# A change to a kernel

A Trainium2 kernel in raw Bass. Each change is traced through the code before it is run; then its result is given, and at the end why.

## The inputs

From the reference program:

~~~python
D_MODEL = 1024
BATCH = 1
SEQ = 256
DEPTH = 2
CHUNK = 64
Q_BLOCK = 128
EPS = 1e-6
N_A_LAYERS = DEPTH // 2
N_B_LAYERS = DEPTH - N_A_LAYERS
A_HEADS = 6
A_HEAD_DIM = 128
A_WIDTH = A_HEADS * A_HEAD_DIM
CONV_K = 4
B_HEADS = 6
QK_NOPE = 128
QK_ROPE = 64
V_HEAD = 128
Q_LORA = 256
KV_LORA = 256
B_WIDTH = B_HEADS * V_HEAD
ROPE_THETA = 10000.0
N_MEM = 256
MEM_HEADS = 4
MEM_HEAD_DIM = 64
MEM_WIDTH = MEM_HEADS * MEM_HEAD_DIM
D_FF = 2816
MIX_WIDTH = A_WIDTH + MEM_WIDTH
A_IN = 4 * A_WIDTH + 2 * A_HEADS + MEM_WIDTH
B_IN = Q_LORA + MEM_WIDTH
DEPTH_2 = 1
SSM_EXPAND = 2
SSM_D_INNER = SSM_EXPAND * D_MODEL
SSM_HEAD_DIM = 64
SSM_HEADS = SSM_D_INNER // SSM_HEAD_DIM
SSM_GROUPS = 8
SSM_HEADS_PER_GROUP = SSM_HEADS // SSM_GROUPS
SSM_STATE = 128
SSM_CONV = 4
SSM_CHUNK = 128
SSM_CONV_DIM = SSM_D_INNER + 2 * SSM_GROUPS * SSM_STATE
ATT_HEADS = 8
ATT_HEAD_DIM = 128
ATT_WIDTH = ATT_HEADS * ATT_HEAD_DIM
MOBA_BLOCK = 256
MOBA_TOPK = 3
N_BRANCHES = 2
LN_EPS = 1e-5
def setup_inputs(seed=0):
    out = dict(first_inputs(seed))
    for name, value in second_inputs(seed + 1).items():
        if name != "x":
            out[name + "_2"] = value
    for name, value in third_inputs(seed + 2).items():
        if name != "x":
            out[name + "_3"] = value
    return out
def setup_inputs(seed=0):
    import zlib
    import numpy as np
    out = dict(_drawn_inputs(seed))
    spreads = {}
    factors = {'mem_norm': 7.171,
     'b_q_norm': 6.995,
     'kv_in_norm': 4.39,
     'kv_lat_norm': 4.418,
     'ffn_norm_3': 6.903,
     'mix_norm_3': 22.776,
     'b_scale_3': 3.243}
    for name, (base, spread) in spreads.items():
        noise = np.random.default_rng([zlib.crc32(name.encode()), seed]).standard_normal(out[name].shape)
        drawn = base * np.exp(spread * noise) if base else spread * noise
        out[name] = __import__('jax').numpy.asarray(drawn.astype(out[name].dtype))
    for name, factor in factors.items():
        out[name] = (out[name] * factor).astype(out[name].dtype)
    return out
~~~

## The kernel

This version passes the check below. Parts that the changes do not touch are left out, as marked.

~~~python
from contextlib import ExitStack, contextmanager
import numpy as np
import concourse.bass as bass
from concourse import mybir
F32 = mybir.dt.float32
F32R = mybir.dt.float32r
I32 = mybir.dt.int32
ALU = mybir.AluOpType
ACT = mybir.ActivationFunctionType
AX_X = mybir.AxisListType.X
P = 128
D = 1024
T = 256
NT = T // P
DC = D // P
# ... lines 16 to 19 left out
SLOTS = 5
LEAD = 3
EPS, LN_EPS, RMS_EPS = 1e-6, 1e-5, 1e-5
ALPHA = 2.0 ** 0.25
CH = 64
NH = 6
DK = 128
MEM = 256
MH, MD = 4, 64
ROPE = 64
LAT = 256
GRP = 8
HPG = 4
SH = GRP * HPG
# ... lines 34 to 38 left out
CONSTS = {}
# ... lines 40 to 43 left out
    CONSTS[_name] = (_at, _at + _cols)
# ... lines 45 to 67 left out
    put("epsilon", np.tile(np.array([EPS, 1e-5]), (P, 1)))
# ... lines 69 to 72 left out
class Count:
    def __init__(self, sem):
        self.sem, self.base, self.sent = sem, 0, 0
    def __call__(self, n):
        return self.sem, self.base + n
    def up(self, by=1):
        self.sent += by
        return self.sem, by
class Core:
    def __init__(self, nc, ctx, A):
        self.nc, self.ctx, self.A = nc, ctx, A
        self.semaphores, self.named = {}, 0
        self.block = None
        self.wl = self.sb("weights_lo", [P, SLOTS, SLOT], F32R)
        self.raw = nc.alloc_sbuf_tensor_at("weights_raw", [P, SLOTS, SLOT], F32, offset=nc.sbuf_base - SLOTS * SLOT * 4)
        self.wh = self.sb("weights_hi", [P, SLOTS, SLOT], F32R)
        self.const = self.sb("const", [P, CONST_COLS])
        self.x = self.sb("x", [P, NT, D])
        self.h = self.sb("h", [P, DC, T])
        self.hi = self.sb("input_hi", [P, DC, T], F32R)
        self.lo = self.sb("input_lo", [P, DC, T], F32R)
        self.acc = ctx.enter_context(nc.psum_tensor("acc", [P, 4, 512], F32))
        self.work = ctx.enter_context(nc.psum_tensor("work", [P, 4, 512], F32))
        self.root, self.rstd = self.sb("root", [P, 2 * NT]), self.sb("inverse_root", [P, T + NT])
        self.half = self.sb("half_inverse_root", [P, NT])
# ... lines 98 to 100 left out
        self.rounded = ctx.enter_context(nc.semaphore("weights_rounded"))
        self.split = ctx.enter_context(nc.semaphore("weights_split"))
        self.used = ctx.enter_context(nc.semaphore("weights_used"))
        self.banks = self.count_of("output_bank_complete")
        self.quarters, self.added = self.lasting("quarters_complete"), self.lasting("residual_added")
        self.feeds = self.norms = self.row_feeds = 0
        self.turned, self.fed_hi, self.fed = (self.lasting("input_" + s) for s in ("turned", "rounded", "split"))
        self.squared, self.rooted, self.inverse, self.spread, self.summed, self.ready = (
            self.lasting("input_" + s) for s in ("squared", "rooted", "inverse", "diagonal", "row_summed", "row_ready"))
# ... lines 110 to 115 stand in the diff
    def lasting(self, name):
        return Count(self.ctx.enter_context(self.nc.semaphore(name)))
    def sb(self, name, shape, dt=F32):
        return self.ctx.enter_context(self.fresh(name, shape, dt))
    def fresh(self, name, shape, dt):
        self.named += 1
        return self.nc.sbuf_tensor(f"{name}_{self.named}", shape, dt)
    def c(self, name):
        a, b = CONSTS[name]
        return self.const[:, a:b]
    def count_of(self, name):
        if name not in self.semaphores:
            self.semaphores[name] = Count(self.ctx.enter_context(self.nc.semaphore(name)))
        return self.semaphores[name]
# ... lines 130 to 134 left out
    def stage(self, items=0, join=False):
        first = self.taken
# ... lines 137 to 148 left out
    def rows(self, w, r0, kc):
        self.items.append(([(slice(0, w.shape[1]), w[r0:r0 + kc * P, :].rearrange("(k p) n -> p k n", p=P))], kc, w.shape[1], None))
    def halves(self, gate, up, g0, u0, k0, gain):
        parts = [(slice(j * FSTEP, (j + 1) * FSTEP), w[k0 * P:(k0 + 4) * P, c0:c0 + FSTEP].rearrange("(k p) n -> p k n", p=P))
                 for j, (w, c0) in enumerate(((gate, g0), (up, u0)))]
        self.items.append((parts, 4, 2 * FSTEP, None if gain is None else (gain, k0)))
    def raw_item(self, n):
        _, kc, cols, _ = self.items[n]
        return self.raw[:, n % SLOTS, 0:kc * cols]
# ... lines 158 to 165 stand in the diff
            parts, kc, _, _ = self.items[n]
            landed = self.landed[n % SLOTS]
            for cols, src in parts:
                sp.dma_start(self.raw_item(n).rearrange("p (k n) -> p k n", k=kc)[:, :, cols], src).then_inc(*landed.up(16))
            self.landing.append(landed.sent)
            self.issued += 1
    def round_weights(self, act, upto):
        upto = min(upto, self.taken + LEAD)
        while self.n_rounded < min(len(self.items), upto):
# ... lines 175 to 177 left out
            act.wait_ge(self.landed[n % SLOTS].sem, self.landing[n])
            if gain is None:
                last = self.nc.scalar.activation(self.wh[:, n % SLOTS, 0:kc * cols], raw, ACT.Copy)
            else:
                g = self.g[gain[0]]
                for k in range(kc):
                    last = self.nc.scalar.activation(hi[:, k, :], raw[:, k * cols:(k + 1) * cols], ACT.Copy,
                                                     scale=g[:, gain[1] + k:gain[1] + k + 1])
            last.then_inc(self.rounded, 1)
            self.n_rounded += 1
    def split_weights(self, dve, upto):
        upto = min(upto, self.taken + LEAD)
        while self.n_split < min(len(self.items), upto):
            n = self.n_split
            _, kc, cols, gain = self.items[n]
            raw, hi, lo = self.raw_item(n), self.item(n)[0], self.item(n)[1]
            dve.wait_ge(self.rounded, n + 1)
# ... lines 195 to 203 left out
            last.then_inc(self.split, 1)
            self.n_split += 1
    def arrived(self, pe, n):
        pe.wait_ge(self.split, n + 1)
    def project(self, pe, n, out, pair, before=None):
        wh, wl = self.item(n)
        hi, lo = pair
# ... lines 211 to 213 left out
        if before is None:
            order = [(m, k) for m in range(parts) for k in range(kc)]
        else:
            order = [(m, k) for k0 in range(0, kc, 4) for m in range(parts) for k in range(k0, min(k0 + 4, kc))]
# ... lines 218 to 227 left out
    def accumulate(self, pe, n, pair, first, last_item):
        wh, wl = self.item(n)
        hi, lo = pair
        kc = wh.shape[1]
        self.arrived(pe, n)
        order = [(m, k) for m in range(DC) for k in range(kc)] if last_item else \
# ... lines 234 to 245 left out
        wh, wl = self.item(n)
        hi, lo = pair
# ... lines 248 to 258 left out
        wh, wl = self.item(n)
        hi, lo = pair
# ... lines 261 to 272 left out
        wh, wl = self.item(n)
        hi, lo = pair
        t, half = q
        kc, ts, cols = wh.shape[1], slice(t * P, (t + 1) * P), slice(half * 512, (half + 1) * 512)
# ... lines 277 to 284 left out
        order = tail.order
# ... lines 286 to 306 left out
        t, half = q
# ... lines 308 to 317 left out
BY_TOKENS = ((0, 0), (0, 1), (1, 0), (1, 1))
BY_HALVES = ((0, 0), (1, 0), (0, 1), (1, 1))
class Feed:
    def __init__(self, K, src, order, gain=None, norm=False, row=False):
        self.K, self.src, self.order, self.gain, self.norm, self.row = K, src, order, gain, norm, row
        self.turns_left = 4
    def begin(self, ready, late=False):
        K = self.K
        self.late = late
        self.ready = ready
        self.n, K.feeds = K.feeds, K.feeds + 1
# ... lines 329 to 336 left out
        K = self.K
        t, half = self.order[i]
# ... lines 339 to 343 left out
            last = K.nc.tensor.transpose(self.bank(i)[:, c * P:(c + 1) * P], self.src[:, t, at:at + P], K.c("ident"))
# ... lines 345 to 347 left out
        K, nc = self.K, self.K.nc
        t, half = self.order[i]
        act.wait_ge(*K.turned(4 * self.n + i + 1))
        ts = slice(t * P, (t + 1) * P)
# ... lines 352 to 361 left out
        K, nc = self.K, self.K.nc
        t, half = self.order[i]
        dve.wait_ge(*K.fed_hi(4 * self.n + i + 1))
        ts = slice(t * P, (t + 1) * P)
# ... lines 366 to 376 left out
        K, nc = self.K, self.K.nc
# ... lines 378 to 388 left out
        K, nc = self.K, self.K.nc
# ... lines 390 to 395 left out
            nc.vector.tensor_tensor(K.diag[:, :, :], K.c("ident").unsqueeze(1).to_broadcast([P, NT, P]),
                                    self.rcol.unsqueeze(2).to_broadcast([P, NT, P]), ALU.mult).then_inc(*K.spread.up())
# ... lines 398 to 403 left out
        K = self.K
# ... lines 405 to 408 left out
        K = self.K
# ... lines 410 to 433 left out
        self.K, self.feed, self.order = K, feed, feed.order
    def begin(self):
        K = self.K
        self.at, self.quarter_at = K.added.sent, K.quarters.sent
        at = self.at
        self.feed.begin(lambda i: K.added(at + i + 1))
# ... lines 440 to 444 left out
        K, feed = self.K, self.feed
# ... lines 446 to 453 left out
        K, feed = self.K, self.feed
# ... lines 455 to 465 left out
class NormTail:
    early = False
    order = BY_TOKENS
    def __init__(self, K, feed, gain, bias=None, first_tokens=False):
        self.K, self.feed, self.rows = K, feed, [v for v in (gain, bias) if v is not None]
# ... lines 471 to 473 left out
    def begin(self):
        K = self.K
        self.at, self.quarter_at = K.added.sent, K.quarters.sent
        self.normed_at, self.centred_at = K.normed.sent, K.centred.sent
        self.rooted, self.step = (K.count_of("residual_" + s) for s in ("rooted", "step"))
        if self.feed:
            self.feed.begin(lambda i: K.normed(self.normed_at + i + 1), late=True)
    def sync_part(self, sp):
        K = self.K
# ... lines 483 to 485 left out
        for i, row in enumerate(self.rows):
# ... lines 487 to 489 left out
        K, nc, feed = self.K, self.K.nc, self.feed
# ... lines 491 to 502 left out
    def vector_part(self, dve, last_item, alpha, scale_of):
        K, nc, feed = self.K, self.K.nc, self.feed
# ... lines 505 to 535 left out
        def split(t):
            if feed:
                feed.split_quarter(dve, 2 * t)
                feed.split_quarter(dve, 2 * t + 1)
# ... lines 540 to 554 left out
class Input:
    def __init__(self, K, src, chunks=DC, pair=None):
        self.K, self.src, self.chunks = K, src, chunks
        self.hi, self.lo = pair or (K.hi, K.lo)
        self.before = 0
        self.rounded, self.split = K.count_of("source_rounded"), K.count_of("source_split")
    def round_chunk(self, act, c):
        if c == 0:
            self.before = self.rounded.sent
        self.K.nc.scalar.activation(self.hi[:, c % DC, :], self.src[:, c, :], ACT.Copy).then_inc(*self.rounded.up())
    def split_chunk(self, dve, c):
        dve.wait_ge(*self.rounded(self.before + c + 1))
        self.K.nc.vector.tensor_tensor(self.lo[:, c % DC, :], self.src[:, c, :], self.hi[:, c % DC, :].bitcast(F32),
                                       ALU.subtract).then_inc(*self.split.up())
# ... lines 569 to 574 left out
    def before_chunk(self, pe, k):
        pe.wait_ge(*self.split(k + 1))
# ... lines 577 to 582 left out
def plan_ffn(K, gate, up, g0, u0, down, gain):
# ... lines 584 to 588 left out
    K.rows(down, (NF - 1) * FSTEP, 2)
def plan_rows(K, w):
    for r in range(0, w.shape[0], 2 * P):
        K.rows(w, r, 2)
# ... lines 593 to 604 stand in the diff
    groups = [([name], v.rearrange("(c p) -> c p", p=P)) for name, v in vectors]
    for names, v in ((["ffn1_0", "ffn1_1"], A["ffn1_norm"]), (["mix_0", "mix_1"], A["mix_norm"]),
                     (["ffn2_0", "ffn2_1"], A["ffn2_norm"]), (["mix3_0", "mix3_1"], A["mix_norm_3"]),
                     (["ffn3_00", "ffn3_01", "ffn3_10", "ffn3_11"], A["ffn_norm_3"].rearrange("a b d -> (a b) d")),
                     ([f"conv_a{k}" for k in range(4)], A["a_conv"][0]), ([f"conv_s{k}" for k in range(4)], A["conv_w_2"])):
        groups.append((names, v.rearrange("n (c p) -> (n c) p", p=P)))
    K.g, pieces, at = {}, [], 0
    for names, v in groups:
# ... lines 613 to 616 left out
        while done < n:
            k = min(n - done, P - (at + done) % P)
            pieces.append(((at + done) // P, (at + done) % P, k, v[done:done + k, :]))
# ... lines 620 to 690 stand in the diff
                                                ("squared", "summed", "rooted", "inverse", "normed"))
    sq = K.h if squares is None else squares
    with ExitStack() as e, K.stage() as (block, _):
        wide_root = e.enter_context(K.fresh("wide_root", [P, 2, T], F32))
        @block.sync
        def _(sp):
            K.load_weights(sp)
        @block.scalar
        def _(act):
            for c in range(0, chunks, 2):
                nc.scalar.activation(sq[:, c:c + 2, :], src[:, c:c + 2, :], ACT.Square).then_inc(*squared.up())
            act.wait_ge(*summed(1))
            nc.scalar.activation(wide_root[:, 0, :], K.acc[:, 0, 0:T], ACT.Sqrt, bias=K.c("epsilon")[:, 0:1],
                                 scale=1.0 / (chunks * P)).then_inc(*rooted.up())
        @block.tensor
        def _(pe):
            for c in range(chunks):
                pe.wait_ge(*squared(c // 2 + 1))
                last = nc.tensor.matmul(K.acc[:, 0, 0:T], K.c("ones"), sq[:, c, :], start=(c == 0), stop=(c == chunks - 1))
            last.then_inc(*summed.up())
        @block.vector
        def _(dve):
            dve.wait_ge(*rooted(1))
            nc.vector.reciprocal(wide_root[:, 1, :], wide_root[:, 0, :]).then_inc(*inverse.up())
            dve.wait_ge(*inverse(1))
            for c in range(chunks):
                nc.vector.scalar_tensor_tensor(out=dst[:, c, :], in0=src[:, c, :], scalar=gain[:, c:c + 1],
                                               in1=wide_root[:, 1, :], op0=ALU.mult, op1=ALU.mult).then_inc(*normed.up())
def ffn(K, feed, tail, alpha=1.0, join=True):
    nc, norm = K.nc, feed.norm
# ... lines 721 to 723 left out
    with ExitStack() as e:
# ... lines 725 to 728 left out
        with K.stage(3 * NF, join=join) as (block, n0):
# ... lines 730 to 735 left out
            two = lambda bank: bank.rearrange("p (m t) -> p m t", m=2)
            @block.sync
            def _(sp):
                tail.sync_part(sp)
                K.load_weights(sp)
            @block.tensor
            def _(pe):
                def part(bank, n, c0, w0, before=None):
                    wh, wl = K.item(n)
# ... lines 745 to 836 left out
def project_out(K, src, chunks, tail, alpha=1.0, inp=None):
    nc, passed = K.nc, inp
    inp = inp or Input(K, src, chunks=chunks)
    items = chunks // 2
    with ExitStack() as e, K.stage(items, join=passed is not None) as (block, n0):
# ... lines 842 to 845 left out
        def _(sp):
            if not passed:
                tail.sync_part(sp)
            K.load_weights(sp)
# ... lines 850 to 865 left out
        def _(act):
            inp.scalar_part(act)
            K.round_weights(act, n0 + LEAD)
            for i in range(items):
                K.round_weights(act, n0 + i + 1 + LEAD)
                for c in range(DC + 2 * i, min(DC + 2 * i + 2, chunks)):
                    act.wait_ge(K.used, n0 + i + 1)
                    inp.round_chunk(act, c)
            tail.scalar_part(act)
# ... lines 875 to 885 left out
def project_features(K, src, chunks, dst, pair=None):
    nc = K.nc
    added = K.count_of("output_added")
    inp = Input(K, src, chunks=chunks, pair=pair)
    items = chunks // 2
    with K.stage(items) as (block, n0):
        @block.sync
        def _(sp):
            K.load_weights(sp)
        @block.tensor
        def _(pe):
            for i in range(items):
                inp.before_chunk(pe, 2 * i + 1)
                c = 2 * i % DC
                K.accumulate(pe, n0 + i, (inp.hi[:, c:c + 2, :], inp.lo[:, c:c + 2, :]), i == 0, i == items - 1)
        @block.scalar
        def _(act):
            inp.scalar_part(act)
            K.round_weights(act, n0 + LEAD)
            for i in range(items):
                K.round_weights(act, n0 + i + 1 + LEAD)
                for c in range(DC + 2 * i, min(DC + 2 * i + 2, chunks)):
                    act.wait_ge(K.used, n0 + i + 1)
                    inp.round_chunk(act, c)
# ... lines 910 to 925 left out
    with K.stage(join=True) as (block, _):
        @block.sync
        def _(sp):
            for t in range(NT):
                sp.wait_ge(*K.normed(tail.normed_at + 2 * t + 2))
                sp.dma_start(out[0, t * P:(t + 1) * P, :], K.x[:, t, :]).then_inc(*stored.up(16))
            sp.wait_ge(*stored(16 * NT))
def project_jobs(K, jobs, inp=None, norm=False, scale=None, chunks_of=None, gated=None):
    nc = K.nc
    passed, scaled, multiplied = (K.count_of("projection_" + s) for s in ("passed_on", "scaled", "multiplied"))
    with ExitStack() as e:
        tmp = e.enter_context(K.fresh("projection", [P, 2, 2, T], F32)) if norm else None
        with K.stage(len(jobs), join=isinstance(inp, Feed)) as (block, n0):
# ... lines 939 to 941 left out
            def _(sp):
                K.load_weights(sp)
# ... lines 944 to 1006 left out
def project_tokens(K, dst_of, sizes, norm=False, func=ACT.Copy):
    nc = K.nc
    passed = K.count_of("projection_passed_on")
    with K.stage(len(sizes)) as (block, n0):
        @block.sync
        def _(sp):
            K.load_weights(sp)
# ... lines 1014 to 1039 left out
        def _(dve):
            K.split_weights(dve, n0 + len(sizes) + LEAD)
def project_conv(K, dst, taps, inp, norm=False, bias=None):
    nc = K.nc
    zeroed, raw, tap, silued = (K.count_of("conv_" + s) for s in ("zeroed", "raw_ready", "tap_added", "silued"))
    items = dst.shape[1] // 2
# ... lines 1046 to 1048 left out
        with K.stage(items, join=isinstance(inp, Feed)) as (block, n0):
            bank = lambda i: K.work[:, i % 4, :].rearrange("p (m t) -> p m t", m=2)
            @block.sync
            def _(sp):
                K.load_weights(sp)
            @block.tensor
            def _(pe):
                for i in range(items):
                    if i >= 4:
                        pe.wait_ge(*raw(i - 3))
                    K.project(pe, n0 + i, K.work[:, i % 4, :], (K.hi, K.lo),
                              (lambda k: inp.before_chunk(pe, k)) if inp and i == 0 else None)
                    if i == 0 and inp:
                        inp.sum_row(pe)
# ... lines 1063 to 1116 left out
def attend(K, heads, terms, v_of, out_of, scale, mask=None, width=P):
    nc = K.nc
    scored, scaled, maxed, negated, exped, inverse, normed, turned, turned_copied, mixed, copied = (
        K.count_of("attention_" + s) for s in ("scored", "scaled", "maxed", "negated", "exped", "inverse",
                                             "normed", "turned", "turned_copied", "mixed", "copied"))
# ... lines 1122 to 1126 left out
        rows = lambda h: slice(64 * (h % 2), 64 * (h % 2) + 64) if width == 64 else slice(0, P)
        with K.stage() as (block, _):
            @block.sync
            def _(sp):
                K.load_weights(sp)
# ... lines 1132 to 1219 left out
        def _(dve):
            for n, op in enumerate(ops):
                if n:
                    dve.wait_ge(*step(n))
                op().then_inc(*step.up())
def group_norm(K, src, groups, per, scale_width, eps, combine, scratch=None, squares=None):
    nc = K.nc
    squared, summed, rooted, inverse, spread, rowed, done = (K.count_of("group_norm_" + s) for s in (
        "squared", "summed", "rooted", "inverse", "diagonals", "rows_ready", "done"))
    pairs, columns = groups // 2, groups * NT
    with ExitStack() as e:
        sq = squares if squares is not None else e.enter_context(K.fresh("squares", [P, 2, 2 * per, T], F32))
        diag = scratch if scratch is not None else e.enter_context(K.fresh("diagonals", [P, 2, 2 * NT, P], F32))
        col = e.enter_context(K.fresh("norm_columns", [P, 2, columns], F32))
        bank = lambda g: K.work[:, g % 4, :].rearrange("p (a t) -> p a t", a=2)
        steps = len(combine(0, bank(0)))
        with K.stage() as (block, _):
            @block.sync
            def _(sp):
                K.load_weights(sp)
# ... lines 1240 to 1251 left out
            def _(pe):
                for g in range(pairs):
                    pe.wait_ge(*squared(g + 1))
                    for a in range(2):
                        for t in range(NT):
                            at = (2 * g + a) * NT + t
# ... lines 1258 to 1268 left out
            def _(dve):
# ... lines 1270 to 1280 left out
                for g in range(pairs):
# ... lines 1282 to 1284 left out
                    for op in combine(2 * g, bank(g)):
                        op().then_inc(*done.up())
                        dve.wait_ge(*done(done.sent))
def softplus(K, dst, z, e, u, l):
    nc = K.nc
    v, s = K.count_of("softplus_vector"), K.count_of("softplus_scalar")
    with K.stage() as (block, _):
        @block.vector
        def _(dve):
# ... lines 1294 to 1296 left out
            nc.vector.tensor_tensor(e, e, l, ALU.subtract).then_inc(*v.up())
# ... lines 1298 to 1301 left out
            nc.vector.tensor_copy(dst, l).then_inc(*v.up())
            dve.wait_ge(*v(5))
            nc.vector.tensor_tensor(z, e, z, ALU.subtract).then_inc(*v.up())
            dve.wait_ge(*s(2))
            nc.vector.tensor_tensor(dst, dst, l, ALU.add).then_inc(*v.up())
            dve.wait_ge(*v(7))
            nc.vector.reciprocal(e, u).then_inc(*v.up())
# ... lines 1309 to 1311 left out
            nc.vector.tensor_tensor(dst, dst, z, ALU.add).then_inc(*v.up())
        @block.scalar
        def _(act):
            act.wait_ge(*v(3))
            nc.scalar.activation(e, e, ACT.Exp).then_inc(*s.up())
            act.wait_ge(*v(6))
            nc.scalar.activation(l, u, ACT.Ln).then_inc(*s.up())
def delta_mixer(K, inp):
    nc, A = K.nc, K.A
    N = NH * NT
    with ExitStack() as e:
        def sb(name, shape):
            return e.enter_context(K.fresh(name, shape, F32))
        qkv = sb("qkv", [P, 3 * NH, T])
        gate = sb("gate", [P, NH, T])
        qm = sb("q_mem", [P, 2, T])
# ... lines 1328 to 1335 stand in the diff
        vtok = sb("v_tokens", [P, N, P])
        small = sb("delta_small", [P, 16, N])
        al = sb("a_log_bias", [P, 2, NH])
# ... lines 1339 to 1353 left out
        def row(col):
            return col.unsqueeze(2).to_broadcast([P, N, P])
        turned, copied = K.count_of("transposed"), K.count_of("copied")
        small_turned, small_copied = K.count_of("small_transposed"), K.count_of("small_copied")
        loaded, gated = K.count_of("inputs_loaded"), K.count_of("gates_ready")
        with K.stage() as (block, _):
            @block.sync
            def _(sp):
                sp.dma_start(al[:, 0, :], A["a_A_log"][0:1, :].to_broadcast([P, NH])).then_inc(*loaded.up(16))
                sp.dma_start(al[:, 1, :], A["a_dt_bias"][0:1, :].to_broadcast([P, NH])).then_inc(*loaded.up(16))
                K.load_weights(sp)
            @block.tensor
            def _(pe):
# ... lines 1367 to 1370 left out
                for b in range(6):
                    if b >= 4:
                        pe.wait_ge(*copied(b - 3))
                    for j in range(4):
                        hh, t = 2 * (b % 3) + j // 2, j % 2
                        src = qkv[:, (NH if b < 3 else 2 * NH) + hh, t * P:(t + 1) * P]
                        last = nc.tensor.transpose(K.work[:, b % 4, j * P:(j + 1) * P], src, K.c("ident"))
                    last.then_inc(*turned.up())
            @block.vector
            def _(dve):
# ... lines 1381 to 1388 left out
                for b in range(6):
                    dst = (ktok if b < 3 else vtok)[:, 4 * (b % 3):4 * (b % 3) + 4, :]
# ... lines 1391 to 1393 left out
            def _(act):
                act.wait_ge(*loaded(32))
                act.wait_ge(*small_copied(1))
                nc.scalar.activation(h_t(beta), ba[:, :, 0:NH].rearrange("p t h -> p h t"), ACT.Sigmoid)
                nc.scalar.activation(al[:, 0, :], al[:, 0, :], ACT.Exp).then_inc(*gated.up())
# ... lines 1399 to 1493 left out
            def _(sp):
                K.load_weights(sp)
# ... lines 1496 to 1551 left out
            def _(act):
                for q in range(G, STEPS):
                    act.wait_ge(*first(q + 1))
                    if q >= 2 * G:
                        act.wait_ge(*second(q - 2 * G + 1))
                    nc.scalar.activation(Y[:, parts(q), :].rearrange("p n i -> p (n i)"), first_bank(q), ACT.Copy)\
                        .then_inc(*taken.up())
# ... lines 1559 to 1561 left out
            def _(dve):
                v = vec
                nc.vector.tensor_tensor(kb[:, :, :], ktok[:, :, :], row(kbs), ALU.mult).then_inc(*v.up())
                nc.vector.tensor_tensor(ktok[:, :, :], ktok[:, :, :], row(ekd), ALU.mult).then_inc(*v.up())
                nc.vector.tensor_tensor(qT, qT, heads(E[:, :, :]), ALU.mult).then_inc(*v.up())
                dve.wait_ge(*prod(1))
                nc.vector.tensor_copy(U[:, :, :].rearrange("p n i -> p (n i)"), K.acc[:, 0:3, :].rearrange("p b i -> p (b i)"))\
                    .then_inc(*v.up())
# ... lines 1570 to 1581 left out
            def _(act):
                act.wait_ge(*prod(2))
                nc.scalar.activation(WT[:, :, :].rearrange("p n i -> p (n i)"), K.work[:, 0:3, :].rearrange("p b i -> p (b i)"),
                                     ACT.Copy).then_inc(*exps.up())
# ... lines 1586 to 1667 left out
        def _(pe):
            for j in range(m):
                last = nc.tensor.matmul(K.acc[0:ROPE, j // 2, (j % 2) * T:(j % 2 + 1) * T], K.c("swap")[0:ROPE, :],
                                        x[:, j, :], start=True, stop=True)
            last.then_inc(*swapped.up())
        @block.vector
        def _(dve):
            dve.wait_ge(*swapped(1))
            s3 = K.acc[0:ROPE, :, :].rearrange("p b i -> p (b i)")[:, 0:m * T].rearrange("p (m t) -> p m t", m=m)
            nc.vector.tensor_tensor(tmp, s3, sin.unsqueeze(1).to_broadcast([ROPE, m, T]), ALU.mult).then_inc(*step.up())
            nc.vector.tensor_tensor(x, x, cos.unsqueeze(1).to_broadcast([ROPE, m, T]), ALU.mult).then_inc(*step.up())
            dve.wait_ge(*step(2))
            nc.vector.tensor_tensor(x, x, tmp, ALU.add).then_inc(*step.up())
# ... lines 1681 to 1692 left out
            def _(sp):
                sp.dma_start(pos[:, :], A["positions"][0:1, :].to_broadcast([ROPE, T])).then_inc(*loaded.up(16))
                K.load_weights(sp)
# ... lines 1696 to 1719 left out
            def _(act):
                act.wait_ge(*v(9))
                nc.scalar.activation(sin, ang[:, :], ACT.Sin).then_inc(*s.up())
                nc.scalar.activation(cos, ang[:, :], ACT.Sin, scale=0.5).then_inc(*s.up())
# ... lines 1724 to 1739 left out
            def _(sp):
                K.load_weights(sp)
# ... lines 1742 to 1766 left out
            def _(dve):
                inp.vector_part(dve)
                K.split_weights(dve, n0 + LEAD)
                K.split_weights(dve, n0 + NH // 2 + LEAD)
# ... lines 1771 to 1797 left out
            def _(sp):
                K.load_weights(sp)
# ... lines 1800 to 1820 left out
            def _(dve):
                inp.vector_part(dve)
                K.split_weights(dve, n0 + LEAD)
                K.split_weights(dve, n0 + 2 + LEAD)
# ... lines 1825 to 1844 left out
def hybrid_attention(K, feed, dtT):
    nc, bg = K.nc, K.g["b_gate"]
    with ExitStack() as e:
# ... lines 1848 to 1857 left out
        with K.stage(21, join=True) as (block, n0):
            VI, QI, GI, DI, OI = n0, n0 + 4, n0 + 12, n0 + 16, n0 + 17
            work = lambda i: K.work[:, i % 4, :].rearrange("p (m t) -> p m t", m=2)
            @block.sync
            def _(sp):
                K.load_weights(sp)
# ... lines 1864 to 2092 left out
                def silu(i):
                    act.wait_ge(*tap(6 * i + 6))
                    c = 2 * pair_of(i)
                    nc.scalar.activation(xbc[:, c:c + 2, :], summed_taps[:, i % 2, :, :], ACT.Silu).then_inc(*silued.up())
# ... lines 2097 to 2206 left out
def hybrid_gates(K, xbc, xlo, before, tail):
# ... lines 2208 to 2212 left out
    with ExitStack() as e:
# ... lines 2214 to 2218 left out
        with K.stage(20, join=True) as (block, n0):
            lo_done, mixed_done = lo_ready(0)[1], mixed(0)[1]
            GI, OI = n0 + 8, n0 + 12
            pairs = lambda v, b: v[:, 2 * b:2 * b + 2, :].rearrange("p c t -> p (c t)")
            @block.sync
            def _(sp):
                sp.wait_ge(*before)
                tail.sync_part(sp)
                K.load_weights(sp)
# ... lines 2228 to 2531 left out
def gating_mixer(K, x_in, tail):
    nc, A = K.nc, K.A
    with ExitStack() as e:
# ... lines 2535 to 2545 left out
        with K.stage() as (block, _):
            @block.sync
            def _(sp):
                sp.dma_start(ws[:, :, :], A["a_w_s_3"][0].rearrange("h t s -> t h s")).then_inc(*loaded.up(16))
                sp.dma_start(bs[:, :, :].rearrange("p h t -> p (h t)"),
                             A["a_b_s_3"].rearrange("a h t -> a (h t)").to_broadcast([P, GH * P])).then_inc(*loaded.up(16))
                K.load_weights(sp)
# ... lines 2553 to 2571 left out
            def _(act):
# ... lines 2573 to 2577 left out
                nc.scalar.activation(col[:, 1, :], col[:, 0, :], ACT.Sqrt, bias=K.c("epsilon")[:, 0:1],
                                     scale=1.0 / (2 * D)).then_inc(*rooted.up())
            @block.vector
            def _(dve):
# ... lines 2582 to 2592 left out
                dve.wait_ge(*loaded(32))
# ... lines 2594 to 2608 left out
def pool_mixer(K, x_in, tail):
    nc, A = K.nc, K.A
    PAD = 16
    with ExitStack() as e:
# ... lines 2613 to 2617 left out
            def _(dve):
                for m in (a, b, c):
                    nc.vector.memset(m[:, :, 0:PAD], 0.0).then_inc(*ready.up())
# ... lines 2621 to 2623 left out
        ops, src = [], a
        for n, dst in enumerate((b, c, b, c)):
            ops.append(lambda n=n, dst=dst, src=src: nc.vector.tensor_tensor(
                dst[:, 2 * n:, PAD:], src[:, 2 * n:, PAD:], src[:, 2 * n:, PAD - 2 ** n:PAD + T - 2 ** n], ALU.add))
            src = dst
# ... lines 2629 to 2632 left out
        for n, m in enumerate((b, c, b, c)):
            ops.append(lambda n=n, m=m: nc.vector.scalar_tensor_tensor(
                out=pooled[:, 2 * n:2 * n + 2, :], in0=m[:, 2 * n:2 * n + 2, PAD:], scalar=1.0 / WINDOWS[n],
                in1=a[:, 2 * n:2 * n + 2, PAD:], op0=ALU.mult, op1=ALU.subtract))
        vector_chain(K, ops)
# ... lines 2638 to 2657 stand in the diff
        AW = NH * DK
# ... lines 2659 to 2664 stand in the diff
        for i in range(NH // 2):
            K.columns(A["w_ukv"], 4 * P * i, 4 * P, 2)
        plan_ffn(K, gu[1], gu[1], 0, FF, dn[1], "ffn1_1")
        plan_columns(K, A["b_w_in"][0], 0, LAT + MH * MD, "mix_1")
# ... lines 2669 to 2697 left out
        plan_rows(K, A["b_w_out_3"][0])
        plan_ffn(K, f3[1, 1], f3[1, 1], 0, FF, o3[1, 1], "ffn3_11")
        def next_ffn(order=BY_HALVES):
# ... lines 2701 to 2714 stand in the diff
        project_out(K, K.h, DC, FeedTail(K, second))
        latent = mixer(None)
        ffn(K, second, FeedTail(K, latent))
        with ExitStack() as e:
# ... lines 2719 to 2734 left out
        first = next_ffn(BY_TOKENS)
        ffn(K, plain[2], NormTail(K, first, A["ln3_g_2"], A["ln3_b_2"]), alpha=ALPHA)
        for layer in range(2):
            mix, second = mixer(K.g[f"mix3_{layer}"]), next_ffn()
            ffn(K, first, FeedTail(K, mix))
            first = next_ffn()
# ... lines 2741 to 2765 left out
~~~

## The check

Each version is built for the chip and then run in the instruction-level simulator with its race detector on. The run must end, and the outputs must be finite and agree with the reference within bounds. A version can fail by a data race, a semaphore race, a deadlock, NaN or inf, wrong values, a read of memory that it has not written, or a refusal by the build. The simulator fills memory that was never written with NaN and refuses most reads of bytes that still belong to an earlier tile. The race detector takes semaphore waits and drains, with what follows from them, as order. Queue order serves between TensorE's matmuls and transposes, except in the row-tile case below; on another engine it does not order a compute instruction's write after an earlier compute instruction's read, whatever the distance. It also counts as data races, when nothing orders them, two engines on one PSUM bank and 32-partition quadrant, reads included; two matmuls from different row tiles of one tiling mode into one bank and quadrant; and two Pool instructions in which different Q7 cores both read or both write the same 16 partitions, the cores being counted from each operand's start partition. A wait on an engine's compute instruction covers its earlier compute instructions. Most reads of SBUF or PSUM bytes last written under another tensor's name are refused, padding included.

## Change 1, to the kernel above

~~~diff
--- before.py
+++ after.py
@@ -110,6 +110,7 @@
         self.halved = self.lasting("input_inverse_halved")
         self.normed, self.rows_loaded, self.centred, self.scaled = (
             self.lasting(s) for s in ("residual_normed", "gain_rows_loaded", "residual_centred", "residual_scaled"))
+        self.constants_loaded = self.lasting("constants_loaded")
         self.items, self.landing = [], []
         self.issued = self.n_rounded = self.n_split = 0
         self.taken = 0
@@ -158,8 +159,8 @@
     def item(self, n):
         _, kc, cols, _ = self.items[n]
         return [w[:, n % SLOTS, 0:kc * cols].rearrange("p (k n) -> p k n", k=kc) for w in (self.wh, self.wl)]
-    def load_weights(self, sp):
-        while self.issued < min(len(self.items), self.taken + SLOTS):
+    def load_weights(self, sp, upto=None):
+        while self.issued < min(len(self.items), self.taken + SLOTS if upto is None else upto):
             n = self.issued
             if n >= SLOTS:
                 sp.wait_ge(self.used, n - SLOTS + 1)
@@ -593,12 +594,12 @@
 def plan_columns(K, w, c0, n, gain=None):
     for c in range(c0, c0 + n, FSTEP):
         K.columns(w, c, min(FSTEP, c0 + n - c), w.shape[0] // P, gain)
-def load_inputs(K):
+def start(K, feed):
     nc, A = K.nc, K.A
     rows = K.ctx2.enter_context(K.fresh("vector_rows", [P, 4, P], F32))
     cleared, turned, copied = (K.count_of(s) for s in ("rows_cleared", "transposed", "copied"))
     first_constants, vectors_loaded = K.count_of("identity_loaded"), K.count_of("vectors_loaded")
-    K.arrays_loaded = [K.lasting(f"{name}_loaded") for name in ("mem", "x")]
+    x_loaded = [K.count_of(f"x_tile_{t}_loaded") for t in range(NT)]
     vectors = [("mem_norm", A["mem_norm"]), ("kv_in", A["kv_in_norm"]), ("kvlat", A["kv_lat_norm"]), ("bq", A["b_q_norm"][0]),
                ("aout", A["a_out_norm"][0]), ("conv_b", A["conv_b_2"]), ("ssm_norm", A["ssm_norm_w_2"]),
                ("b_gate", A["b_gate_2"]), ("v_gain", A["a_v_norm_3"][0]), ("pool_scale", A["b_scale_3"][0])]
@@ -620,71 +621,49 @@
             done += k
         at += n
     assert at <= 4 * P
-    def load_rows(queue, part):
-        for tile, p, k, src in part:
-            queue.dma_start(rows[p:p + k, tile, :], src).then_inc(*vectors_loaded.up(16))
-    with K.stage() as (block, _):
+    split_at = CONSTS["tri64"][0]
+    with K.stage(join=True) as (block, _):
+        feed.begin(lambda i: x_loaded[feed.order[i][0]](16))
         @block.gpsimd
         def _(pool):
             nc.gpsimd.memset(rows[:, :, :], 0.0).then_inc(*cleared.up())
         @block.sync
         def _(sp):
-            sp.dma_start(K.const[:, 0:CONSTS["tri64"][0]], A["consts"][:, 0:CONSTS["tri64"][0]])\
-                .then_inc(*first_constants.up(16))
-            for n, (name, dst) in enumerate((("mem", K.mem_tokens), ("x", K.x))):
-                sp.dma_start(dst[:, :, :], A[name][0].rearrange("(t p) d -> p t d", p=P)).then_inc(*K.arrays_loaded[n].up(16))
-            sp.wait_ge(*cleared(1))
-            load_rows(sp, pieces[1::2])
+            sp.dma_start(K.const[:, 0:split_at], A["consts"][:, 0:split_at]).then_inc(*first_constants.up(16))
+            for t in range(NT):
+                sp.dma_start(K.x[:, t, :], A["x"][0, t * P:(t + 1) * P, :]).then_inc(*x_loaded[t].up(16))
             K.load_weights(sp)
+            sp.dma_start(K.const[:, split_at:], A["consts"][:, split_at:]).then_inc(*K.constants_loaded.up(16))
         @block.scalar
         def _(act):
             act.wait_ge(*cleared(1))
-            load_rows(act, pieces[0::2])
+            for tile, p, k, src in pieces:
+                act.dma_start(rows[p:p + k, tile, :], src).then_inc(*vectors_loaded.up(16))
+            for i in range(4):
+                feed.round_quarter(act, i)
+            act.wait_ge(*copied(1))
+            K.round_weights(act, 2)
+            feed.square_rows(act)
             K.round_weights(act, LEAD)
         @block.tensor
         def _(pe):
             pe.wait_ge(*first_constants(16))
+            for i in range(4):
+                feed.turn(pe, i)
             pe.wait_ge(*vectors_loaded(16 * len(pieces)))
             for tile in range(4):
                 last = nc.tensor.transpose(K.acc[:, 0, tile * P:(tile + 1) * P], rows[:, tile, :], K.c("ident"))
             last.then_inc(*turned.up())
         @block.vector
         def _(dve):
+            for i in range(4):
+                feed.split_quarter(dve, i)
             dve.wait_ge(*turned(1))
             nc.vector.tensor_copy(K.params[:, :], K.acc[:, 0, :]).then_inc(*copied.up())
+            dve.wait_ge(*copied(1))
+            K.split_weights(dve, 2)
+            feed.invert_root(dve)
             K.split_weights(dve, LEAD)
-def load_constants(K):
-    loaded, start = K.count_of("constants_loaded"), CONSTS["tri64"][0]
-    with K.stage() as (block, _):
-        @block.sync
-        def _(sp):
-            sp.dma_start(K.const[:, start:], K.A["consts"][:, start:]).then_inc(*loaded.up(16))
-def await_constants(K):
-    loaded = K.count_of("constants_loaded")
-    with K.stage() as (block, _):
-        @block.sync
-        def _(sp):
-            sp.wait_ge(*loaded(0))
-def feed_now(K, feed, loaded):
-    feed.begin(lambda i: loaded(16))
-    with K.stage() as (block, _):
-        @block.sync
-        def _(sp):
-            K.load_weights(sp)
-        @block.tensor
-        def _(pe):
-            for i in range(4):
-                feed.turn(pe, i)
-        @block.scalar
-        def _(act):
-            for i in range(4):
-                feed.round_quarter(act, i)
-            feed.square_rows(act)
-        @block.vector
-        def _(dve):
-            for i in range(4):
-                feed.split_quarter(dve, i)
-            feed.invert_root(dve)
 def rms_norm(K, src, dst, gain, chunks=DC, squares=None):
     nc = K.nc
     squared, summed, rooted, inverse, normed = (K.count_of("norm_" + s) for s in
@@ -1328,8 +1307,7 @@
         baT = sb("beta_a_features", [2 * NH, 1, T])
         ba = sb("beta_a_raw", [P, NT, 2 * NH])
         project_conv(K, qkv, [K.g[f"conv_a{k}"] for k in range(4)], inp, norm=True)
-        project_jobs(K, [(gate[:, 2 * i:2 * i + 2, :], ACT.Silu, None) for i in range(3)] +
-                     [(baT[:, :, :], ACT.Copy, None), (qm[:, :, :], ACT.Copy, None)], norm=True)
+        gates_and_memory(K, gate, baT, qm)
         inner = e.enter_context(ExitStack())
         sb = lambda name, shape: inner.enter_context(K.fresh(name, shape, F32))
         ktok = sb("k_tokens", [P, N, P])
@@ -2638,20 +2616,134 @@
         project_jobs(K, [(K.h[:, 2 * i:2 * i + 2, :], ACT.Copy, None) for i in range(4)], inp=Input(K, pooled),
                      scale=K.g["pool_scale"], chunks_of=lambda i: slice(2 * i, 2 * i + 2))
         project_out(K, K.h, DC, tail)
-def memory_keys(K):
-    feed = Feed(K, K.mem_tokens, BY_HALVES, K.g["mem_norm"], norm=True, row=True)
-    feed_now(K, feed, K.arrays_loaded[0])
-    project_jobs(K, [(K.mem_k[:, layer, :, :], ACT.Copy, None) for layer in range(2)], norm=True, inp=feed)
-    project_tokens(K, lambda layer, t: K.mem_v[:, layer, t, :], [T, T], norm=True)
+def gates_and_memory(K, gate, baT, qm):
+    nc, A = K.nc, K.A
+    with ExitStack() as e:
+        sb = lambda name, shape, dt=F32: e.enter_context(K.fresh(name, shape, dt))
+        tmp, mem, col = sb("projection", [P, 2, 2, T]), sb("mem_tokens", [P, NT, D]), sb("mem_columns", [P, 3, NT])
+        mhi, mlo = sb("mem_hi", [P, DC, T], F32R), sb("mem_lo", [P, DC, T], F32R)
+        loaded, scaled, passed, turned = (K.count_of(s) for s in (
+            "inputs_loaded", "projection_scaled", "projection_passed_on", "transposed"))
+        squared, rooted, inverse, normed = (K.count_of("norm_" + s) for s in ("squared", "rooted", "inverse", "normed"))
+        rounded, split = K.count_of("source_rounded"), K.count_of("source_split")
+        with K.stage(9) as (block, n0):
+            KI, VI = n0 + 5, n0 + 7
+            two = lambda bank: bank.rearrange("p (m t) -> p m t", m=2)
+            row = lambda rows, m: K.rstd[0:rows, 0:T].unsqueeze(1).to_broadcast([rows, m, T])
+            @block.sync
+            def _(sp):
+                sp.dma_start(mem[:, :, :], A["mem"][0].rearrange("(t p) d -> p t d", p=P)).then_inc(*loaded.up(16))
+                K.load_weights(sp)
+                sp.wait_ge(*K.constants_loaded(K.constants_loaded.sent))
+            @block.tensor
+            def _(pe):
+                for i in range(5):
+                    if i == 4:
+                        pe.wait_ge(*scaled(1))
+                    K.project(pe, n0 + i, K.work[:, i % 4, :], (K.hi, K.lo))
+                    if i == 2:
+                        for j in range(4):
+                            t, half = j // 2, j % 2
+                            pe.wait_ge(*normed(t + 1))
+                            for c in range(4):
+                                at = half * 512 + c * P
+                                last = nc.tensor.transpose(K.acc[:, j, c * P:(c + 1) * P], mem[:, t, at:at + P], K.c("ident"))
+                            last.then_inc(*turned.up())
+                pe.wait_ge(*split(4))
+                for layer in range(2):
+                    pe.wait_ge(*scaled(2 + layer))
+                    K.project(pe, KI + layer, K.work[:, 1 + layer, :], (mhi, mlo))
+                for layer in range(2):
+                    wh, wl = K.item(VI + layer)
+                    K.arrived(pe, VI + layer)
+                    pe.wait_ge(*scaled(4 + layer))
+                    for t in range(NT):
+                        o, ts = K.work[:, (3 + layer) % 4, t * T:(t + 1) * T], slice(t * P, (t + 1) * P)
+                        for c in range(DC):
+                            nc.tensor.matmul(o, mhi[:, c, ts], wh[:, c], start=(c == 0), stop=False)
+                            nc.tensor.matmul(o, mhi[:, c, ts], wl[:, c], start=False, stop=False)
+                            last = nc.tensor.matmul(o, mlo[:, c, ts], wh[:, c], start=False, stop=(c == DC - 1))
+                    last.then_inc(K.used, 1)
+            @block.scalar
+            def _(act):
+                def silu(i):
+                    act.wait_ge(*scaled(i + 1))
+                    nc.scalar.activation(gate[:, 2 * i:2 * i + 2, :], tmp[:, i % 2, :, :], ACT.Silu).then_inc(*passed.up())
+                K.round_weights(act, n0 + 1 + LEAD)
+                silu(0)
+                for t in range(NT):
+                    act.wait_ge(*loaded(16))
+                    nc.scalar.activation(mlo[:, 4 * t:4 * t + 4, :].rearrange("p c i -> p (c i)"), mem[:, t, :], ACT.Square,
+                                         accum_out=col[:, 0, t:t + 1]).then_inc(*squared.up())
+                act.wait_ge(*squared(NT))
+                nc.scalar.activation(col[:, 1, :], col[:, 0, :], ACT.Sqrt, bias=K.c("epsilon")[:, 0:1], scale=1.0 / D)\
+                    .then_inc(*rooted.up())
+                for i in (1, 2):
+                    K.round_weights(act, n0 + i + 1 + LEAD)
+                    silu(i)
+                for j in range(4):
+                    t, half = j // 2, j % 2
+                    act.wait_ge(*turned(j + 1))
+                    for c in range(4):
+                        at = 4 * half + c
+                        last = nc.scalar.activation(mhi[:, at, t * P:(t + 1) * P], K.acc[:, j, c * P:(c + 1) * P], ACT.Copy,
+                                                    scale=K.g["mem_norm"][:, at:at + 1])
+                    last.then_inc(*rounded.up())
+                    if j == 0:
+                        K.round_weights(act, n0 + 4 + LEAD)
+                K.round_weights(act, n0 + 5 + LEAD)
+                for layer in range(2):
+                    K.round_weights(act, KI + layer + 1 + LEAD)
+                    act.wait_ge(K.used, KI + layer + 1)
+                    nc.scalar.activation(K.mem_k[:, layer, :, :], two(K.work[:, 1 + layer, :]), ACT.Copy)
+                for layer in range(2):
+                    K.round_weights(act, VI + layer + 1 + LEAD)
+                    act.wait_ge(K.used, VI + layer + 1)
+                    nc.scalar.activation(K.mem_v[:, layer, :, :], two(K.work[:, (3 + layer) % 4, :]), ACT.Copy)
+            @block.vector
+            def _(dve):
+                def scale(i):
+                    dve.wait_ge(K.used, n0 + i + 1)
+                    if i >= 2 and i < 3:
+                        dve.wait_ge(*passed(i - 1))
+                    bank = K.work[:, i % 4, :]
+                    if i < 3:
+                        ins = nc.vector.tensor_tensor(tmp[:, i % 2, :, :], two(bank), row(P, 2), ALU.mult)
+                    elif i == 3:
+                        ins = nc.vector.tensor_tensor(baT[:, :, :], bank[0:2 * NH, 0:T].unsqueeze(1), row(2 * NH, 1), ALU.mult)
+                    else:
+                        ins = nc.vector.tensor_tensor(qm[:, :, :], two(bank), row(P, 2), ALU.mult)
+                    ins.then_inc(*scaled.up())
+                K.split_weights(dve, n0 + 1 + LEAD)
+                scale(0)
+                dve.wait_ge(*rooted(1))
+                nc.vector.reciprocal(col[:, 2, :], col[:, 1, :]).then_inc(*inverse.up())
+                dve.wait_ge(*inverse(1))
+                for t in range(NT):
+                    nc.vector.tensor_scalar(mem[:, t, :], mem[:, t, :], col[:, 2, t:t + 1], None, ALU.mult).then_inc(*normed.up())
+                for i in (1, 2, 3):
+                    K.split_weights(dve, n0 + i + 1 + LEAD)
+                    scale(i)
+                for j in range(4):
+                    t, half = j // 2, j % 2
+                    dve.wait_ge(*rounded(j + 1))
+                    for c in range(4):
+                        at = 4 * half + c
+                        last = nc.vector.scalar_tensor_tensor(
+                            out=mlo[:, at, t * P:(t + 1) * P], in0=K.acc[:, j, c * P:(c + 1) * P],
+                            scalar=K.g["mem_norm"][:, at:at + 1], in1=mhi[:, at, t * P:(t + 1) * P].bitcast(F32),
+                            op0=ALU.mult, op1=ALU.subtract)
+                    last.then_inc(*split.up())
+                K.split_weights(dve, n0 + 5 + LEAD)
+                scale(4)
+                for i in range(4):
+                    K.split_weights(dve, KI + i + 1 + LEAD)
 def build(nc, A, out):
     with ExitStack() as ctx:
         K = Core(nc, ctx, A)
         memory = ctx.enter_context(ExitStack())
         K.mem_k = memory.enter_context(K.fresh("mem_keys", [P, 2, 2, MEM], F32))
         K.mem_v = memory.enter_context(K.fresh("mem_values", [P, 2, NT, MH * MD], F32))
-        for c in (0, MH * MD):
-            for layer in range(2):
-                plan_columns(K, A["w_mem_kv"][layer], c, MH * MD)
         gu, dn = A["ffn1_w_gu"], A["ffn1_w_down"]
         gu2, dn2 = A["ffn2_w_gu"], A["ffn2_w_down"]
         plan_ffn(K, gu[0], gu[0], 0, FF, dn[0], "ffn1_0")
@@ -2659,6 +2751,9 @@
         plan_columns(K, A["a_w_in"][0], 0, 4 * AW)
         plan_columns(K, A["a_w_in"][0], 4 * AW, 2 * NH)
         plan_columns(K, A["a_w_in"][0], 4 * AW + 2 * NH, MH * MD)
+        for c in (0, MH * MD):
+            for layer in range(2):
+                plan_columns(K, A["w_mem_kv"][layer], c, MH * MD)
         plan_rows(K, A["w_out"][0])
         plan_ffn(K, gu2[0], gu2[0], 0, FF, dn2[0], "ffn2_0")
         plan_columns(K, A["w_dkv"], 0, LAT + ROPE, "kv_in")
@@ -2701,14 +2796,9 @@
             return Feed(K, K.x, order, norm=True, row=True)
         def mixer(gain):
             return Feed(K, K.x, BY_HALVES, gain, norm=True, row=True)
+        first = next_ffn(BY_TOKENS)
         with ExitStack() as K.ctx2:
-            K.mem_tokens = K.ctx2.enter_context(K.fresh("mem_tokens", [P, NT, D], F32))
-            load_inputs(K)
-            load_constants(K)
-            memory_keys(K)
-            await_constants(K)
-            first = next_ffn()
-            feed_now(K, first, K.arrays_loaded[1])
+            start(K, first)
         mix, second = mixer(K.g["mix_0"]), next_ffn()
         ffn(K, first, FeedTail(K, mix), join=True)
         delta_mixer(K, mix)
~~~

### Trace

1. The hunks in order.
 - `Core` gains the lasting semaphore `constants_loaded`.
 - `load_weights` gains `upto`.
 - `load_inputs`, `load_constants`, `await_constants` and `feed_now` become one `start` stage with `join=True`. It touches `rows`, `K.const`, `K.x`, `K.params`, `acc` bank 0 and the feed's quarters.
 - `delta_mixer` calls `gates_and_memory` in place of `project_jobs`.
 - `memory_keys` goes. `gates_and_memory` does nine items, with new buffers `tmp`, `mem`, `col`, `mhi`, `mlo`, all four `work` banks and all four `acc` banks.
 - The `w_mem_kv` items move behind the `a_w_in` items.
 - `first` becomes BY_TOKENS and is made before `start`.

2. `upto`: the expression parses as `min(len, (taken + SLOTS) if upto is None else upto)`. No printed caller passes `upto`, so the bound is unchanged.

3. Item order. `a_w_in` columns 0 to 3072 make 12 items: nine for the convolution (18 chunks), three for the gate. Then come one for `2 * NH`, one for the memory query, and four for `w_mem_kv` (c=0 for both layers, then c=256). After the convolution, n0..n0+2 are gates, n0+3 is `baT`, n0+4 is `qm`, n0+5 and n0+6 are keys, n0+7 and n0+8 values. `K.stage(9)`, `KI = n0 + 5` and `VI = n0 + 7` agree.

4. `start`, inputs and gains. Does anything read `K.const` before it lands? PE waits `first_constants(16)`. ACT and DVE reach the feed's constants only behind `turned` and `fed_hi`, which follow that wait. Row pieces are DMAed by ACT after `cleared(1)`; PE waits 16 times the piece count. Rounding with a gain reads `K.params`: ACT waits `copied(1)` first, and DVE also waits `copied(1)` before `split_weights(dve, 2)`. Each x tile has its own semaphore at 16, and `feed.order[i][0]` selects t = 0, 0, 1, 1. Closed.

5. `start`, deadlock. SP issues five items with no `used` wait since n < 5. ACT: four quarters, `copied(1)`, two items, the squares, then the third. DVE: four quarters, the copy after `turned(1)`, two splits, `invert_root`. PE's printed waits are only on DMAs, with none on ACT or DVE. No cycle appears in the printed waits.

6. `start`, bank 0 of `acc`. The row transposes write `K.acc[:, 0, ...]` after `feed.turn` for i = 0..3, with no printed PE wait on `fed_hi` or on the split. If `Feed.bank(0)` were `acc` bank 0, ACT and DVE reads would race with PE. The body of `bank` is left out, so this cannot be settled from the printed lines. The next PE writes to `acc`, in the ffn, follow a wait for split weights; DVE splits only after its copy out of bank 0, so those are ordered.

7. `rows` is released when `K.ctx2` closes, and the ffn is joined, possibly with no barrier. Who could overwrite those bytes early? ACT has passed `copied(1)` and DVE `turned(1)`, both after PE's last read of `rows`. Their later writes are ordered. How `stage` treats a join with `self.block = None` is left out.

8. The late constants. They are issued in `start` and awaited by SP in `gates_and_memory` at `constants_loaded.sent` = 16. Before, the memory feed and its projections ran between the issue and the await, so the feed reads only the first part. The convolution's taps come from `K.params`. The next stage in `delta_mixer` is unjoined, behind SP's wait.

9. The memory norm. `mem` lands, and ACT waits `loaded(16)` before each Square. The Square output goes to `mlo` as scratch, 4 chunks of 256 = 1024 elements per token tile, `accum_out` to `col[:, 0, t]`. ACT waits `squared(2)` before the root. DVE waits `rooted(1)`, inverts, waits `inverse(1)`, then scales `mem` in place, ordered behind both Square reads. PE transposes tile t after `normed(t + 1)`. DVE's later writes of `mlo` follow `rooted(1)`, so write after write is ordered.

10. The `acc` banks. j = 0..3 each own one bank. ACT reads bank j after `turned(j + 1)`, DVE after `rounded(j + 1)`, and PE never rewrites a bank. ACT on j+1 with DVE on j are different banks, which the Trainium skill's PSUM page measures as clean. PE waits `split(4)` before using `mhi` and `mlo`. `in0` in PSUM with the other inputs in SBUF is legal for DVE.

11. The `work` banks. Items 0..3 use banks 0..3. Item 4 uses bank 0 after `scaled(1)`. Keys use banks 1 and 2 after `scaled(2)` and `scaled(3)`; values use bank 3 after `scaled(4)` and bank 0 after `scaled(5)`, which is the `qm` read. Each is the count that follows DVE's read of that bank. ACT reads the results only after `used` reaches the item's number plus one. In a value bank, token 1's `start=True` clears the bits for the bank; token 0's group is finished by then, and the PSUM page says only bits are cleared, not data.

12. `tmp` has two slots: `scale(2)` reuses slot 0 after `passed(1)`. One increment per silu makes that exact.

13. Deadlock in the nine items. ACT rounds to item n0+3, then `silu(0)` needs `scaled(1)`, met after item n0. In the middle, ACT rounds n0+6 after j = 0's copies, needing only `turned(1)`; DVE's split to n0+7 before `scale(3)` therefore proceeds. PE's item 4 needs `scaled(1)` and n0+4 split, both early. Last: value layer 1 rounds to n0+11, whose slot needs `used` n0+7, met after key layer 1; DVE's last bound KI+7 = n0+12 is the `taken + LEAD` cap. The value loop's increment stands at layer level, one per item. No cycle.

14. Shapes and space. Value output is 128 tokens by 256 columns per t, so `two(bank)` matches `[P, NT, 256]`. The new buffers are about 28 KiB, released before the mixer's own working tiles are allocated; the growth is modest. `mem_k` and `mem_v` are written before the mixer's later stages.

15. Forecast: printed waits cover every new access except the one that depends on `Feed.bank`. The riskiest new access is the in-place scaling of `mem` with `mlo` as scratch, closed by `dve.wait_ge(*rooted(1))`. The residual risk is step 6's bank 0 and the joined first stage. A pass is the likelier result.

Verdict before the run: it passes the check (chance of passing: 66 in 100).

### Result

The version passed the check. It also gave the right result on a Trainium2 chip.

## Why change 1 passed

A near version failed with a semaphore race:

~~~text
SemaphoreRace: PE (I-128) waits for semaphore $131 x_loaded >= 16, which can be met by SP (I-57) (incremented it to 16) and also by SP (I-58) (incremented it to 32): on hardware the wait may pass after either.
~~~

From that version to this one:

~~~diff
--- before.py
+++ after.py
@@ -599,5 +599,6 @@
     rows = K.ctx2.enter_context(K.fresh("vector_rows", [P, 4, P], F32))
     cleared, turned, copied = (K.count_of(s) for s in ("rows_cleared", "transposed", "copied"))
-    first_constants, vectors_loaded, x_loaded = (K.count_of(s) for s in ("identity_loaded", "vectors_loaded", "x_loaded"))
+    first_constants, vectors_loaded = K.count_of("identity_loaded"), K.count_of("vectors_loaded")
+    x_loaded = [K.count_of(f"x_tile_{t}_loaded") for t in range(NT)]
     vectors = [("mem_norm", A["mem_norm"]), ("kv_in", A["kv_in_norm"]), ("kvlat", A["kv_lat_norm"]), ("bq", A["b_q_norm"][0]),
                ("aout", A["a_out_norm"][0]), ("conv_b", A["conv_b_2"]), ("ssm_norm", A["ssm_norm_w_2"]),
@@ -623,5 +624,5 @@
     split_at = CONSTS["tri64"][0]
     with K.stage(join=True) as (block, _):
-        feed.begin(lambda i: x_loaded(16 * (feed.order[i][0] + 1)))
+        feed.begin(lambda i: x_loaded[feed.order[i][0]](16))
         @block.gpsimd
         def _(pool):
@@ -631,5 +632,5 @@
             sp.dma_start(K.const[:, 0:split_at], A["consts"][:, 0:split_at]).then_inc(*first_constants.up(16))
             for t in range(NT):
-                sp.dma_start(K.x[:, t, :], A["x"][0, t * P:(t + 1) * P, :]).then_inc(*x_loaded.up(16))
+                sp.dma_start(K.x[:, t, :], A["x"][0, t * P:(t + 1) * P, :]).then_inc(*x_loaded[t].up(16))
             K.load_weights(sp)
             sp.dma_start(K.const[:, split_at:], A["consts"][:, split_at:]).then_inc(*K.constants_loaded.up(16))
~~~

The easiest place to break was the load of `K.x` in `start`. The tiles are loaded by two DMAs, and the first feed turns tile 0 without waiting for tile 1. In the near version both DMAs incremented one semaphore, `x_loaded`, and the wait for tile 0 was `x_loaded(16 * (feed.order[i][0] + 1))`, that is >= 16. The message names that wait on PE (I-128) and says that SP's I-57 (to 16) and I-58 (to 32) can both meet it.

The Trainium skill's DMA page gives the chip-side ground: up to 16 engines finish a DMA independently, so with two DMAs in flight on one semaphore a count of 16 may mix increments of both, and only a full count that no uncounted increment can help to meet means that all data landed.

This version makes `x_loaded` a list, increments `x_loaded[t].up(16)` and waits `x_loaded[feed.order[i][0]](16)`. Each semaphore then has one DMA and one full count of 16. The shared counter of the row pieces is safe because its wait takes the whole total: `vectors_loaded(16 * len(pieces))` is met only when every piece has landed. In `gates_and_memory`, the `work` banks are reused behind `scaled` and read behind `K.used`, as `pe.wait_ge(*scaled(2 + layer))` shows.

The trace in hindsight. The forecast was right. Step 4 decided it: "Each x tile has its own semaphore at 16" names the line the near version lacked, though not the shared-count hazard it closes. Step 13's "DVE's last bound KI+7 = n0+12" is right: the loop's last `KI + i + 1 + LEAD` at i = 3 is n0+5+3+1+3 = n0+12; `upto` is an exclusive end, so the last item split is n0+11. Its slot is the one that needs `used` n0+7, so the no-cycle finding stands. The pass settles, for the simulator, the doubts of steps 6 and 7, which rested on left-out lines (`bank`, `stage`).

To carry over. When one load is cut into several DMAs and consumers wait for the first piece alone, check that each piece waited for separately has its own semaphore, that every wait takes the total of all pieces, or that every increment a wait does not count is ordered after that wait or after the increments it counts.
